# A change to a kernel

A Trainium2 kernel in raw Bass. Each change is traced through the code before it is run; then its result is given, and at the end why.

## The inputs

From the reference program:

~~~python
D_MODEL = 1024
BATCH = 1
SEQ = 512
DEPTH = 1
CHUNK = 64
N_META = 16
PAD = CHUNK - N_META
A_KDIM = 128
A_HEADS = D_MODEL // A_KDIM
A_FDIM = A_HEADS * A_KDIM
A_WIDTH = D_MODEL // 2
A_VDIM = A_WIDTH // A_HEADS
POOL_WINDOWS = (2, 4, 8, 16)
B_GROUPS = 4
B_WIDTH = D_MODEL // 2
B_GDIM = B_WIDTH // B_GROUPS
N_BRANCH = 2
SPLITS = (A_FDIM, 2 * A_FDIM, 2 * A_FDIM + A_WIDTH, 2 * A_FDIM + 2 * A_WIDTH,
          2 * A_FDIM + 2 * A_WIDTH + B_WIDTH, 2 * A_FDIM + 2 * A_WIDTH + B_WIDTH + D_MODEL)
IN_COLS = 2 * A_FDIM + 2 * A_WIDTH + B_WIDTH + N_BRANCH * D_MODEL
D_FF = ((8 * D_MODEL // 3 + 127) // 128) * 128
CONV_W = 3
EPS = 1e-6
DEPTH_2 = 2
HEAD_DIM = 64
N_Q_HEADS = 12
N_KV_HEADS_A = 4
N_MEM_HEADS = 4
N_MEM = 256
MIX_WIDTH = (N_Q_HEADS + N_MEM_HEADS) * HEAD_DIM
W_IN_A = (N_Q_HEADS + 2 * N_KV_HEADS_A + N_MEM_HEADS) * HEAD_DIM
W_IN_B = (3 * N_Q_HEADS + N_MEM_HEADS) * HEAD_DIM
WINDOW = 128
BLOCK = 128
GRID_W = 64
NA_ROWS_MAX = 8
NA_COLS = 16
def setup_inputs(seed=0):
    out = dict(first_inputs(seed))
    for name, value in second_inputs(seed + 1).items():
        if name != "x":
            out[name + "_2"] = value
    return out
def setup_inputs(seed=0):
    import zlib
    import numpy as np
    out = dict(_drawn_inputs(seed))
    spreads = {}
    factors = {'b_f': 8.0,
     'head_norm_g': 2.733,
     'conv_b': 8.0,
     'norm_mix_2': 6.479,
     'norm_ffn_2': 2.726,
     'norm_mem_2': 8.0,
     'norm_final_2': 2.875,
     'sink_a_2': 4.831}
    for name, (base, spread) in spreads.items():
        noise = np.random.default_rng([zlib.crc32(name.encode()), seed]).standard_normal(out[name].shape)
        drawn = base * np.exp(spread * noise) if base else spread * noise
        out[name] = __import__('jax').numpy.asarray(drawn.astype(out[name].dtype))
    for name, factor in factors.items():
        out[name] = (out[name] * factor).astype(out[name].dtype)
    return out
~~~

## The kernel

This version passes the check below. Parts that the changes do not touch are left out, as marked.

~~~python
from contextlib import ExitStack
import concourse.bass as bass
from concourse import mybir
from concourse.alu_op_type import AluOpType as ALU
ACT = mybir.ActivationFunctionType
AX = mybir.AxisListType
F32 = mybir.dt.float32
F32R = mybir.dt.float32r
U8 = mybir.dt.uint8
P = 128
D = 1024
KD = D // P
SEQ = 512
META = 16
T1 = META + SEQ
HALF = T1 // 2
CONV = SEQ + 4
QLO = T1 - CONV
EPS = 1e-6
HEADS = D // P
KEYS = META + SEQ // 2
# ... lines 22 to 24 left out
CHUNKS = SEQ // P
# ... lines 26 to 32 left out
QH = 12
KVA = 4
MH = 4
AH = QH + MH
NMEM = 256
# ... lines 38 to 42 left out
UNIT = KD * P
def columns():
    at, n = {}, 0
# ... lines 46 to 48 left out
        at[name] = n
# ... lines 50 to 53 left out
    at, n = {}, 0
    for name, width in (("ident", P), ("ones", P), ("eps", 1), ("slopes", QH), ("pair_ones", P), ("restart", T1),
                        ("first_counts", 64)):
        at[name] = n
# ... lines 58 to 60 left out
def build(nc, t):
    pc, cc = columns(), constant_columns()
    ctx = ExitStack()
    with ctx:
        def sem(name):
            return ctx.enter_context(nc.semaphore(name))
        fixed = [(nc.sbuf_usable_end - nc.sbuf_bytes_remaining + 31) // 32 * 32]
        def sb(at, name, shape, dt=F32):
            size = 1 if dt == U8 else 4
            for n in shape[1:]:
                size *= n
            x = nc.alloc_sbuf_tensor_at(name, shape, dt, offset=at[0])
            at[0] += (size + 31) // 32 * 32
            return x
        par = sb(fixed, "par", [P, pc["all"]])
# ... lines 76 to 80 left out
        stat = sb(fixed, "stat", [P, 13, 6])
# ... lines 82 to 89 left out
        H = sb(fixed, "H", [P, KD, T1])
        z_hi = sb(fixed, "z_hi", [P, KD, T1], F32R)
        z_lo = sb(fixed, "z_lo", [P, KD, T1], F32R)
        region = fixed[0]
        at = [region]
        qf = sb(at, "qf", [P, 2 * HEADS, T1])
# ... lines 96 to 99 left out
        V = sb(at, "V", [P, CHUNKS, WIDTH])
        V0 = sb(at, "V0", [META, WIDTH])
# ... lines 102 to 112 stand in the diff
        rstd = sb(at, "rstd", [P, T1])
        sig = sb(at, "sig", [P, T1])
        row_scale = rstd
# ... lines 116 to 118 left out
        at = [scratch + 5 * 4 * T1]
        zt = [sb(at, f"zt{i}", [P, T1]) for i in range(2)]
        ta = sb(at, "ta", [P, T1])
        tb = sb(at, "tb", [P, T1])
        at = [region + 2 * HEADS * 4 * T1]
        mix_hi = sb(at, "mix_hi", [P, KD, T1], F32R)
        mix_lo = sb(at, "mix_lo", [P, KD, T1], F32R)
        at = [region]
# ... lines 127 to 137 left out
        at = [k_lo_unused]
# ... lines 139 to 146 left out
        at = [scratch + 5 * 4 * T1]
# ... lines 148 to 157 left out
        at = [region]
# ... lines 159 to 172 left out
        at = [fixed[0] - 2 * 4 * KD * T1]
        ls_third = sb(at, "ls2", [P, 4, 3 * P])
        last_bias = sb(at, "bias2", [P, 3 * NMEM])
        bias = [(first_bias, sb([(spare_bias, early_con)[l]], f"bias1_{l}", [P, 3 * NMEM]), last_bias)
# ... lines 177 to 181 left out
        at = [scratch]
# ... lines 183 to 199 left out
        ps = [ctx.enter_context(nc.psum_tensor(f"ps{i}", [P, 2, 512], F32)) for i in range(4)]
        def out528(i):
            return ps[i][:, :, 0:HALF]
        def out516(i):
            return ps[i][:, :, 0:CONV // 2]
        def late(x):
            return x[:, QLO:T1]
        def two(x):
            return x.rearrange("p (b n) -> p b n", b=2)
        masks = all_masks[:, 0:LEVELS * P].rearrange("p (g l b) -> p g l b", g=2, l=LEVELS)
        meta_mask = all_masks[0:META, LEVELS * P + 2:]
        ident = con[:, cc["ident"]:cc["ident"] + P]
# ... lines 212 to 215 left out
        def vec(name, i=0):
            return par[:, bass.ds(pc[name] + i, 1)]
# ... lines 218 to 235 left out
        def last_keys():
            return chunked(kk[:, KEYS:], 2)[:, :, ::-1]
        def chunked(x, n):
            return x.rearrange("p (c t) -> p c t", c=n)
        x_loaded = [sem(f"x_loaded{c}") for c in range(CHUNKS)]
        ident_loaded, meta_loaded, par_loaded = sem("ident_loaded"), sem("meta_loaded"), sem("par_loaded")
        const_loaded, late_loaded = sem("const_loaded"), sem("late")
        w_loaded = [sem("w_loaded0"), sem("w_loaded1")]
        hi_done = sem("hi_done")
# ... lines 245 to 256 stand in the diff
        mx = stage("mx", "clear", "ln", "scan", "sub", "exp", "mul_r", "mul_l", "k", "kd_sub", "kd_exp", "log_k", "less", "qe_exp",
                   "qe", "turn", "score_read", "kdt", "meta", "states", "vh", "o", "o_read")
        oas = stage("oa", "sq", "inv", "scaled", "z", "hi", "lo", "last_lo", "pin_lo", "sum")
        brs = stage("br", "sig", "a", "mixed", "hi", "lo")
# ... lines 261 to 267 left out
        def rounds(prefix, *counts, start={}):
            sems = stage(prefix, *counts[0])
            base, out = {n: start.get(n, 0) for n in sems}, []
            for c in counts:
                out.append(Round(sems, dict(base)))
# ... lines 273 to 280 stand in the diff
        n2, norm_a0, norm_f0, norm_a1, norm_f1 = rounds("late", late_counts, twice, late_counts,
                                                             {**late_counts, "z": KD}, late_counts)
        norm_a, norm_f = (norm_a0, norm_a1), (norm_f0, norm_f1)
        fin_x = sem("fin_x")
        ffn_counts = {"conv": 6 * FH, "sig": 2 * FH, "si": 2 * FH, "g": 2 * FH, "hi": 2 * FH, "lo": 2 * FH}
        f1, *ffn2 = rounds("ffn", ffn_counts, {**ffn_counts, "conv": 0}, {**ffn_counts, "conv": 0})
        masks_ready = sem("masks_ready")
        mem_loaded, mem_step, mem_turned = sem("mem_loaded"), sem("mem_step"), sem("mem_turned")
        mem_hi, mem_lo = sem("mem_hi"), sem("mem_lo")
        mem_keys, mem_values = sem("mem_keys"), sem("mem_values")
        att_counts = {"mk_hi": 1, "mk_lo": 1, "scaled": 10, "q_hi": 10, "q_lo": 10, "va": 1, "vd": 1, "v23": 1, "s": 4 * AH, "ls": 4 * AH, "neg": AH, "exp": 4 * AH, "t": 4 * AH,
# ... lines 292 to 296 left out
        ones_set = sem("ones_set")
        rpb_loaded = [sem(f"rpb_loaded{i}") for i in range(3)]
        att_loaded, out_sent = sem("att_loaded"), sem("out_sent")
# ... lines 300 to 311 left out
        UNITS, WIDTHS = {}, []
        for name, count, width in STREAM:
            UNITS[name] = len(WIDTHS)
            WIDTHS += [width] * count
        FREED, so_far = {}, (0, 0)
# ... lines 317 to 328 left out
        def shaped(tokens, x):
            return two(x[:, 0:CONV]) if tokens == CONV else x[:, 0:tokens]
        def z_tile(x, k, tokens):
            return late(x[:, k, :]) if tokens == CONV else x[:, k, 0:tokens]
# ... lines 333 to 337 left out
        def turned_blocks(x):
            return ((blocked(x)[:, 1:], slice(0, 7)), (blocked(x)[:, 0:1], slice(7, 8)))
# ... lines 340 to 349 stand in the diff
            return ps[2 + k % 4 // 2][:, k % 2, k // 4 * NMEM:(k // 4 + 1) * NMEM]
        def ls(r, b):
# ... lines 352 to 370 left out
        HALF_SEQ, DONE = SEQ // 2, (KD - 1) * P
# ... lines 372 to 384 left out
        def head_steps(eng, step, first=0):
# ... lines 386 to 409 left out
        def cols(w, c0, kt=KD, k0=0, width=P):
            return w[k0 * P:(k0 + kt) * P, bass.ds(c0, width)].rearrange("(k p) c -> p k c", p=P)
        def turn_of(level):
            return level + 1 if level <= 3 else level + 3
        @block.sync
        def _(sp):
            sp.dma_start(con[:, 0:P], t["constants"][:, 0:P]).then_inc(ident_loaded, 16)
# ... lines 417 to 423 stand in the diff
                  .then_inc(w_loaded[s], 16)
            w_in = t["w_in"][0]
            n = UNITS["qf"]
            load(n, 0, cols(w_in, 0))
            load(n + 1, 1, cols(w_in, D))
            sp.dma_start(con[:, P:], t["constants"][:, P:]).then_inc(const_loaded, 16)
            with sp.Fori(0, HEADS - 1) as h:
                load(n + 2 * h + 2, 0, cols(w_in, h * P + P))
                load(n + 2 * h + 3, 1, cols(w_in, h * P + (D + P)))
            sp.dma_start(mask_rows[:, :], t["level_masks"]).then_inc(late_loaded, 16)
            sp.dma_start(pool_w[:, :, :], t["w_pool"][0].rearrange("g c d -> c g d")).then_inc(late_loaded, 16)
            for i in range(4):
                load(UNITS["v"] + i, i % 2, cols(w_in, 2 * D, 2, 2 * i, 512), 2, 512)
            for first, c0 in ((0, 2 * D + 2 * WIDTH), (4, 2 * D + WIDTH)):
                with sp.Fori(0, 2) as i:
                    n = UNITS["pinog"] + first + 2 * i
                    load(n, 0, cols(w_in, i * (2 * P) + c0))
# ... lines 441 to 451 left out
            def ffn(tag, w_up, w_down):
                for b, half in enumerate("ab"):
                    if tag == "" and b == 1:
                        sp.wait_ge(used, UNITS["up_a"] + 2)
# ... lines 456 to 513 left out
            for c in range(CHUNKS):
                sp.wait_ge(last[("out_dve", "out_pool")[c % 2]], c // 2 + 1)
                sp.wait_ge(last["out_act"], c + 1)
                sp.dma_start(t["out"][0, c * P:(c + 1) * P, :], out_rows[:, c, :]).then_inc(out_sent, 16)
            sp.wait_ge(out_sent, 16 * CHUNKS)
        @block.gpsimd
        def _(pool):
            for s, count in ((lo_done, 2), (used, 2), (ps_free[0], 1), (ps_free[1], 1), (mx["scan"], 1),
                             (mx["turn"], 1), (mx["score_read"], 2), (mx["o"], 1), (mx["o_read"], 1),
                             (brs["mixed"], 2), (brs["lo"], 2), (f1["lo"], 1)):
# ... lines 524 to 536 stand in the diff
            pool.memset(pool_b[:, :], 0.0).then_inc(pools["step"], 1)
            steps = 3
            for g, w in enumerate(WINDOWS):
                pool.wait_ge(ps_free[g % 2], FREED["pinog"][g % 2] + 2 + g // 2)
# ... lines 541 to 592 left out
            for l in range(2):
# ... lines 594 to 596 left out
                def biases(h, g, r):
# ... lines 598 to 603 left out
                    else:
# ... lines 605 to 612 left out
                        x.then_inc(s["bias"], 1)
                biases(0, 0, 0)
                biases(1, 0, 1)
                pool.wait_ge(used, UNITS[f"out{l}"] + 2)
# ... lines 617 to 620 left out
            for half in range(2):
                c = 2 * half + 1
                pool.wait_ge(last["inv"], 6 * half + 6)
                done = (DONE, 4 * P)[half]
# ... lines 625 to 627 left out
        def _(act):
            def split_hi(n, s, width=UNIT):
                act.wait_ge(w_loaded[s], (n - s) * 8 + 16)
                act.wait_ge(used, n + 1)
                act.activation(w_hi[s][:, 0:width], raw[s][:, 0:width], ACT.Copy).then_inc(hi_done, 1)
            act.preload_act_table_set("sqrt_and_others")
            act.wait_ge(n1["clear"], 1)
            act.wait_ge(meta_loaded, 16)
            act.activation(meta_square[:, :], meta_rows[:, :], ACT.Square, accum_out=stat[0:META, 6, 0:1])\
# ... lines 637 to 669 stand in the diff
                act.wait_ge(*s.at("inv", 1))
                act.activation(stat[0:width, 1, 0:n], stat[0:width, 0, 0:n], ACT.Sqrt).then_inc(s["root"], 1)
            def late_root(s, tokens):
                n, width = pieces(tokens)
                act.wait_ge(*s.at("inv", 1))
                act.activation(stat[0:width, 1, 0:n], stat[0:width, 0, 0:n], ACT.Sqrt).then_inc(s["root"], 1)
            def late_scale(s, tokens, into=row_scale):
                act.wait_ge(*s.at("wide", 1))
                act.activation(shaped(tokens, into), psv(tokens, 3), ACT.Copy).then_inc(s["copied"], 1)
            n = UNITS["qf"]
            def qf_step(h):
                split_hi(n + 2 * h + 2, 0)
                act.wait_ge(used, n + 2 * h + 3)
                act.activation(two(late(sig)), out516(0), ACT.Sigmoid).then_inc(qs["sig"], 1)
                split_hi(n + 2 * h + 3, 1)
# ... lines 685 to 692 stand in the diff
                               bias=lbc[:, 0, h:h + 1]).then_inc(mx["ln"], 1)
            def log_keys(h):
                act.wait_ge(mx["sub"], LEVELS * h)
                act.wait_ge(mx["k"], h + 1)
                act.activation(B[:, 0:KEYS], kk[:, 0:KEYS], ACT.Ln, bias=tiny[:, :])
                act.activation(chunked(B[:, KEYS:], 2), last_keys(), ACT.Ln, bias=tiny[:, :]).then_inc(mx["log_k"], 1)
            n = UNITS["v"]
            act.preload_act_table_set("natural_log_exp_and_others")
            act.wait_ge(lb_step, 3)
            act.activation(lbc[:, 2:4, :], lbc[:, 0:2, :], ACT.Exp).then_inc(lb_step, 1)
            split_hi(n + 2, 0)
            act.wait_ge(lb_step, 10)
            act.wait_ge(ps_free[1], FREED["v"][1] + 1)
            logarithms(0)
            log_keys(0)
            split_hi(n + 3, 1)
            split_hi(n + 4, 0)
            act.wait_ge(used, n + 6)
            act.activation(V0[:, :], ps[1][0:META, 0, :], ACT.Copy).then_inc(ps_free[1], 1)
            act.activation(V[:, 0:2, :], ps[2][:, :, :], ACT.Copy).then_inc(vs["act"], 1)
            split_hi(n + 5, 1)
            n = UNITS["pinog"]
            with act.Fori(0, 2) as i:
                for s in range(2):
                    split_hi(n + 2 * i + s + 2, s)
                    act.wait_ge(used, n + 2 * i + s + 3)
                    act.activation(two(pin[:, 2 * i + s, PADC:]), out528(s), ACT.Copy).then_inc(ps_free[s], 1)
# ... lines 720 to 729 left out
            for j in range(4):
# ... lines 731 to 734 left out
                act.wait_ge(used, n + j + 7)
# ... lines 736 to 784 left out
            def squared(p):
# ... lines 786 to 815 left out
            def residual_squares(name, tokens, sems, g=None, g2=None, order=None):
                n, freed = UNITS[name], FREED[name]
                def one(m, s, width):
                    if sems:
                        act.wait_ge(ps_free[s], freed[s] + 2 + m // 2)
                        hi, x, square = z_tile(z_hi, m, tokens), h_tile(tokens, m), sq[s][:, 0:tokens]
                        if order:
                            z, x = (ur, vr)[s][:, 0:tokens], natural(x)
                            if m >= 2:
                                act.wait_ge(*sems.at("z_lo", m - 1))
                            for to, blocks in turned_blocks(z):
                                done = act.activation(to, x[:, blocks], ACT.Identity, scale=g(m))
                            done.then_inc(sems["z"], 1)
                            act.wait_ge(*sems.at("z", m + 1))
                            act.activation(hi, z, ACT.Copy).then_inc(sems["z_hi"], 1)
                            for to, blocks in turned_blocks(square):
                                done = act.activation(to, x[:, blocks], ACT.Square)
                            done.then_inc(sems["sq"], 1)
                        else:
                            if g:
                                act.activation(hi, x, ACT.Identity, scale=g(m)).then_inc(sems["z_hi"], 1)
                            act.activation(square, x, ACT.Square).then_inc(sems["sq"], 1)
                        if g2:
                            act.activation((ur, vr)[s][:, 0:tokens], x, ACT.Square, scale=g2(m))\
                               .then_inc(sems["sq"], 1)
# ... lines 841 to 894 left out
            def last_squares():
# ... lines 896 to 917 left out
                for half in range(2):
# ... lines 919 to 927 left out
                    for i in range(2):
                        c = 2 * half + i
                        if c == 3:
                            act.activation(out_rows[:, c, 4 * P:DONE], out_rows[:, c, 4 * P:DONE], ACT.Identity,
                                           scale=last_scale(c))
# ... lines 933 to 973 left out
            def layer(l):
                n, freed = UNITS[f"qk{l}"], FREED[f"qk{l}"]
                queries, keys, s = 6, (2, 6)[l], atts[l]
                def rounded_heads(m):
# ... lines 978 to 983 left out
                    if l and (m < queries or m >= queries + keys):
                        for to, of in TURNED:
                            done = act.activation(hi[:, :, to], tile[:, :, of], ACT.Copy)
                    else:
                        done = act.activation(hi, tile, ACT.Copy)
# ... lines 989 to 1023 left out
                def exps(h, r, memory, blocks):
                    for b in blocks:
                        lo, width = span(memory, b, l)
                        act.activation(ls(r, b)[:, lo:lo + width], ls(r, b)[:, lo:lo + width], ACT.Exp,
                                       bias=neg_max[r][:, b:b + 1])\
# ... lines 1029 to 1037 left out
                def step(h, r, n_, g):
# ... lines 1039 to 1044 left out
                    if mid:
                        act.wait_ge(*s.at("neg", h))
                        if l == 0 and not memory:
                            act.activation(sink_exp[(r + 2) % 3][:, :], neg_max[(r + 2) % 3][:, :], ACT.Exp,
                                           bias=vec("sink", h - 1))
# ... lines 1050 to 1080 left out
        def _(dve):
            def split_lo(n, s, width=UNIT):
                dve.wait_ge(hi_done, n + 1)
                dve.tensor_tensor(w_lo[s][:, 0:width], raw[s][:, 0:width], w_hi[s][:, 0:width].bitcast(F32),
                                  ALU.subtract).then_inc(lo_done, 1)
# ... lines 1086 to 1140 stand in the diff
            dve.tensor_tensor(lbc[:, 2, :], lb0, lb1, ALU.max).then_inc(lb_step, 1)
            dve.wait_ge(lb_step, 1)
            dve.tensor_tensor(lbc[:, 0, :], lb0, lbc[:, 2, :], ALU.subtract).then_inc(lb_step, 1)
            dve.tensor_tensor(lbc[:, 1, :], lb1, lbc[:, 2, :], ALU.subtract).then_inc(lb_step, 1)
            def norm_inverse(s, tokens):
                n, width = pieces(tokens)
                v, root, y, yy, f, better = (stat[0:width, i, 0:n] for i in range(6))
                dve.wait_ge(*s.at("sum", 1))
                dve.tensor_scalar(v, ps[2][0:width, 0, 0:n], 1.0 / D, EPS, ALU.mult, ALU.add).then_inc(s["inv"], 1)
                dve.wait_ge(*s.at("root", 1))
                dve.reciprocal(y, root).then_inc(s["inv"], 1)
                dve.wait_ge(*s.at("inv", 2))
                dve.tensor_tensor(yy, y, y, ALU.mult).then_inc(s["inv"], 1)
                dve.wait_ge(*s.at("inv", 3))
                dve.tensor_tensor(f, yy, v, ALU.mult).then_inc(s["inv"], 1)
                dve.wait_ge(*s.at("inv", 4))
                dve.tensor_scalar(f, f, -0.5, 1.5, ALU.mult, ALU.add).then_inc(s["inv"], 1)
                dve.wait_ge(*s.at("inv", 5))
                dve.tensor_tensor(better, y, f, ALU.mult).then_inc(s["inv"], 1)
                dve.wait_ge(*s.at("wide", 1))
# ... lines 1161 to 1165 left out
            def late_inverse(s, tokens, row=0, done=1, roots=1):
                n, width = pieces(tokens)
                v, root, y, yy, f, better = (stat[0:width, row + i, 0:n] for i in range(6))
                dve.wait_ge(*s.at("root", roots))
                dve.reciprocal(y, root).then_inc(s["inv"], 1)
                dve.wait_ge(*s.at("inv", done + 1))
                dve.tensor_tensor(yy, y, y, ALU.mult).then_inc(s["inv"], 1)
                dve.wait_ge(*s.at("inv", done + 2))
                dve.tensor_tensor(f, yy, v, ALU.mult).then_inc(s["inv"], 1)
                dve.wait_ge(*s.at("inv", done + 3))
                dve.tensor_scalar(f, f, -0.5, 1.5, ALU.mult, ALU.add).then_inc(s["inv"], 1)
# ... lines 1177 to 1183 stand in the diff
                split_lo(n + 2 * h + 3, 1)
            def scan(h):
                dve.wait_ge(mx["ln"], h + 1)
                dve.tensor_tensor_scan(A[:, :], restart, lf[:, :], 0.0, ALU.mult, ALU.add).then_inc(mx["scan"], 1)
            def keys(h):
# ... lines 1189 to 1191 left out
                dve.tensor_scalar(kk[:, 0:KEYS], qf[:, 2 * h + 1, 0:KEYS], lbc[:, 2, h:h + 1], lbc[:, 1, h:h + 1],
# ... lines 1193 to 1195 left out
            def less_decay(h):
                dve.wait_ge(mx["scan"], h + 2)
                dve.wait_ge(mx["log_k"], h + 1)
                dve.tensor_tensor(B[:, :], B[:, :], A[:, :], ALU.subtract).then_inc(mx["less"], 1)
# ... lines 1200 to 1274 left out
            def head(h):
# ... lines 1276 to 1307 left out
                for g in range(2):
                    pair = slice(g * 2 * P, (g + 1) * 2 * P)
# ... lines 1310 to 1402 left out
                    dve.wait_ge(*sems.at("sq", done + 1))
# ... lines 1404 to 1413 left out
                            dve.wait_ge(*sems.at("z_hi", m + 1))
                            if order_out:
                                dve.tensor_tensor(lo, (ur, vr)[s][:, 0:tokens], hi, ALU.subtract)\
                                   .then_inc(sems["z_lo"], 1)
                            else:
                                dve.scalar_tensor_tensor(lo, h_tile(tokens, m), g(m), hi, ALU.mult, ALU.subtract)\
                                   .then_inc(sems["z_lo"], 1)
# ... lines 1421 to 1451 left out
                    dve.tensor_tensor(stat[:, 11, 0:4], stat[:, 5, 0:4], stat[:, 5, 0:4], ALU.mult).then_inc(s["inv"], 1)
# ... lines 1453 to 1508 left out
                    dve.tensor_tensor(tile, tile, ps[1][:, half, 0:HALF_SEQ], ALU.add).then_inc(last["add"], 1)
# ... lines 1510 to 1516 left out
                    dve.tensor_scalar(v.rearrange("p (b o) -> p b o", o=1), ps[0][:, :, half:half + 1], 1.0 / D, EPS, ALU.mult, ALU.add).then_inc(last["inv"], 1)
# ... lines 1518 to 1520 left out
                    dve.tensor_tensor(yy, y, y, ALU.mult).then_inc(last["inv"], 1)
                    dve.wait_ge(last["inv"], done + 3)
                    dve.tensor_tensor(f, yy, v, ALU.mult).then_inc(last["inv"], 1)
                    dve.wait_ge(last["inv"], done + 4)
                    dve.tensor_scalar(f, f, -0.5, 1.5, ALU.mult, ALU.add).then_inc(last["inv"], 1)
                    dve.wait_ge(last["inv"], done + 5)
                    dve.tensor_tensor(better, y, f, ALU.mult).then_inc(last["inv"], 1)
# ... lines 1528 to 1601 left out
            def layer(l):
# ... lines 1603 to 1605 left out
                def scaled(m):
                    s_, pair = m % 2, m // 2
# ... lines 1608 to 1612 left out
                def rest_heads(m):
# ... lines 1614 to 1621 left out
                    if l and (m < first_key or m >= first_key + keys):
                        for to, of in TURNED:
                            done = dve.tensor_tensor(lo[:, :, to], tile[:, :, of], hi[:, :, to].bitcast(F32), ALU.subtract)
                    else:
                        done = dve.tensor_tensor(lo, tile, hi.bitcast(F32), ALU.subtract)
# ... lines 1627 to 1701 left out
                def step(h, r, n_, g):
                    banded, front, back, done = n_ < QH, n_ < AH, 2 <= n_ < AH + 2, n_ >= 3
# ... lines 1704 to 1714 left out
                    if done:
                        y = chunked(y_bank(r), 4)
                        sums, total = y[:, :, HD:VS], row_sum[r][:, :].rearrange("p (c o) -> p c o", o=1)
                        factor = rsum[r][:, :].rearrange("p (c o) -> p c o", o=1)
# ... lines 1719 to 1750 left out
                for half in range((1, 2)[l]):
                    count, width = ((2, KVA * HD), (4, 384))[l]
                    final = half == (0, 1)[l]
                    for i in range(count):
                        m = count * half + i
                        first = 8 * i // count
# ... lines 1757 to 1779 left out
        def _(pe):
# ... lines 1781 to 1794 left out
            def outs528(i):
                return [(ps[i][:, b, 0:HALF], b * HALF, HALF) for b in range(2)]
# ... lines 1797 to 1805 stand in the diff
                            outs = outs_of(s)
                        else:
                            outs = outs528(s) if tokens == T1 else [(ps[s][:, 0, 0:tokens], 0, tokens)]
                        if tile_ready:
                            pe.wait_ge(lo_done, n + 2 * i + s + 3)
                            for k in range(kt):
                                if s == 0:
                                    tile_ready(k)
                                x = products(s, k, 0, hi[:, k, :], lo[:, k, :], outs, k == 0, k == kt - 1)
                                if in_unit and s == 1 and k == 3:
                                    in_unit()
                        else:
                            pe.wait_ge(hi_done, n + 2 * i + s + 1)
                            for k in range(kt):
                                rounded(s, k, 0, hi[:, k, :], lo[:, k, :], outs, k == 0)
                            pe.wait_ge(lo_done, n + 2 * i + s + 3)
                            for k in range(kt):
                                x = rest(s, k, 0, hi[:, k, :], outs, k == kt - 1)
                        x.then_inc(used, 1)
                        if after_unit and tile_ready and s == 0:
                            after_unit()
                if tile_ready:
# ... lines 1828 to 1879 stand in the diff
                pe.wait_ge(*s.at("acc", KD + 1))
# ... lines 1881 to 1884 left out
            def norm_spread(s, tokens, row=5, done=6, bank=0):
                n, width = pieces(tokens)
                pe.wait_ge(*s.at("inv", done))
                for c in range(n):
                    b, lo = divmod(c * width, CONV // 2) if tokens == CONV else (bank, c * width)
# ... lines 1890 to 1905 stand in the diff
                pe.wait_ge(lo_done, n + i + 3)
                s = i % 2
                def value_products(into):
                    for kk_ in range(2):
                        k = 2 * i + kk_
                        for zz, ww, a, b in ((z_hi, w_hi, k == 0, False), (z_lo, w_hi, False, False),
                                             (z_hi, w_lo, False, k == KD - 1)):
# ... lines 1913 to 1919 left out
                value_products([(ps[1], 0, 0)]).then_inc(used, 1)
# ... lines 1921 to 2394 left out
    par = np.zeros((P, pc["all"]), np.float32)
# ... lines 2396 to 2436 left out
~~~

## The check

Each version is built for the chip and then run in the instruction-level simulator with its race detector on. The run must end, and the outputs must be finite and agree with the reference within bounds. A version can fail by a data race, a semaphore race, a deadlock, NaN or inf, wrong values, a read of memory that it has not written, or a refusal by the build. The simulator fills memory that was never written with NaN and refuses most reads of bytes that still belong to an earlier tile.

## Change 1, to the kernel above

~~~diff
--- before.py
+++ after.py
@@ -102,11 +102,13 @@
         scratch = at[0]
         at = [first_rows]
         x_rows = sb(at, "x_rows", [P, CHUNKS, D])
-        z_rows = sb(at, "z_rows", [P, CHUNKS, D])
+        zx_hi = sb(at, "zx_hi", [P, KD, T1], F32R)
+        zx_lo = sb(at, "zx_lo", [P, KD, T1], F32R)
         z_meta = sb(at, "z_meta", [P, KD, META])
         meta_rows = sb(at, "meta_rows", [META, D])
         meta_square = sb(at, "meta_square", [META, D])
         assert at[0] <= scratch
+        x_square = sb([scratch], "x_square", [P, D])
         at = [scratch]
         sq = [sb(at, f"sq{i}", [P, T1]) for i in range(2)]
         acc = sb(at, "acc", [P, T1])
@@ -245,12 +247,12 @@
         lo_done = sem("lo_done")
         used = sem("used")
         ps_free = [sem(f"ps_free{i}") for i in range(2)]
-        x_turned, meta_turned = sem("x_turned"), sem("meta_turned")
-        x_copied, meta_copied = sem("x_copied"), sem("meta_copied")
+        meta_turned, meta_copied = sem("meta_turned"), sem("meta_copied")
+        x_copied = {"act": sem("x_copied_act"), "dve": sem("x_copied_dve")}
         lb_step = sem("lb_step")
         def stage(prefix, *names):
             return {n: sem(f"{prefix}_{n}") for n in names}
-        qs = stage("qf", "sig")
+        qs = stage("qf", "sig", "q", "f", "f_sig")
         og_sig = sem("og_sig")
         vs = stage("v", "act", "dve", "exchange", "backward")
         pools = stage("pool", "step", "ready", "sum", "free")
@@ -273,8 +275,9 @@
                 for n in sems:
                     base[n] += c[n]
             return out
-        n1 = stage("first", "clear", "sq", "inv", "root", "rows_pool", "rows_act", "rows_dve", "meta_wide", "meta_z",
-                   "turned", "hi", "lo")
+        n1 = stage("first", "clear", "sq", "inv", "root", "meta_z", "turned", "hi", "lo", "wide", "factor", "scaled",
+                   "scaled_hi", "scaled_lo")
+        RAW_HEADS = 3
         late_counts = {"z": 0, "z_hi": KD, "z_lo": KD, "sq": KD, "acc": KD + 1, "sum": 1, "root": 1, "inv": 6, "wide": 1,
                        "copied": 1}
         twice = {**late_counts, "sq": 2 * KD, "acc": 2 * KD + 2, "root": 2, "inv": 15, "wide": 2}
@@ -340,10 +343,12 @@
         def banks(i):
             return (ps[1][:, 1, :], ps[2][:, 0, :], ps[2][:, 1, :])[i % 3]
         def z_bank(k):
-            i, b = ((1, 0), (1, 1), (2, 0), (2, 1), (3, 0), (3, 1), (1, 0), (1, 1))[k]
+            i, b = ((2, 0), (2, 1), (3, 0), (3, 1), (1, 0), (1, 1), (2, 0), (2, 1))[k]
             return ps[i][:, b, :]
-        def x_bank(c):
-            return ps[(0, 2, 3, 2)[c]]
+        COPIES = {"act": (0, 1, 4, 7), "dve": (5, 2, 3, 6)}
+        def x_copies(k):
+            who = "act" if k in COPIES["act"] else "dve"
+            return x_copied[who], COPIES[who].index(k) + 1
         def first_scale(column, rows=P):
             return stat[0:rows, 5, column:column + 1]
         def turned_memory(k):
@@ -417,7 +422,8 @@
             sp.dma_start(meta_rows[:, :], t["meta_tokens"]).then_inc(meta_loaded, 16)
             for c in range(CHUNKS):
                 sp.dma_start(x_rows[:, c, :], t["x"][0, c * P:(c + 1) * P, :]).then_inc(x_loaded[c], 16)
-            sp.dma_start(par[:, :], t["parameters"]).then_inc(par_loaded, 16)
+                if c == 1:
+                    sp.dma_start(par[:, :], t["parameters"]).then_inc(par_loaded, 16)
             def load(n, s, src, kt=KD, width=P):
                 sp.wait_ge(lo_done, n + 1)
                 sp.dma_start(raw[s][:, 0:kt * width].rearrange("p (k c) -> p k c", k=kt), src)\
@@ -524,13 +530,15 @@
                 pool.nop().then_inc(s, count)
             for name, count in ATT_START.items():
                 pool.nop().then_inc(atts[0][name], count)
-            for c in range(3):
-                lo = 0 if c < 2 else D // 2
-                if c != 1:
-                    pool.wait_ge(n1["inv"], (6, 0, 12)[c])
-                pool.tensor_scalar(z_rows[:, c, lo:], x_rows[:, c, lo:], first_scale(c + 1), 1.0, ALU.mult, ALU.mult)\
-                    .then_inc(n1["rows_pool"], 1)
+            pool.wait_ge(n1["factor"], 2)
+            pool.wait_ge(meta_copied, 1)
+            for k in range(KD):
+                pool.wait_ge(*x_copies(k))
+                if k >= 2:
+                    pool.wait_ge(n1["scaled_lo"], k - 1)
+                pool.tensor_tensor(zt[k % 2][:, :], H[:, k, :], row_scale[:, :], ALU.mult).then_inc(n1["scaled"], 1)
             pool.wait_ge(const_loaded, 16)
+            pool.wait_ge(used, UNITS["qf"] + 2 * RAW_HEADS + 2)
             pool.memset(pin[:, :, 0:PADC], 0.0).then_inc(pools["step"], 1)
             pool.wait_ge(masks_ready, 1)
             pool.memset(pool_a[:, :], 0.0).then_inc(pools["step"], 1)
@@ -637,33 +645,38 @@
                .then_inc(n1["sq"], 1)
             def row_squares(c):
                 act.wait_ge(x_loaded[c], 16)
-                act.activation(z_rows[:, c, :], x_rows[:, c, :], ACT.Square, accum_out=stat[:, 6, c + 1:c + 2])\
+                act.activation(x_square[:, :], x_rows[:, c, :], ACT.Square, accum_out=stat[:, 6, c + 1:c + 2])\
                    .then_inc(n1["sq"], 1)
-            def row_root(first, count, done):
-                act.wait_ge(n1["inv"], done + 1)
-                act.activation(stat[:, 1, first:first + count], stat[:, 0, first:first + count], ACT.Sqrt)\
-                   .then_inc(n1["root"], 1)
+            def x_copy(k):
+                act.wait_ge(n1["lo"], k + 2)
+                act.activation(H[:, k, META:], z_bank(k), ACT.Copy).then_inc(x_copied["act"], 1)
             row_squares(0)
             act.wait_ge(meta_turned, 1)
-            act.activation(H[:, :, 0:META], ps[3][:, 0, 0:KD * META].rearrange("p (k t) -> p k t", k=KD), ACT.Copy)\
+            act.activation(H[:, :, 0:META], ps[0][:, 1, 0:KD * META].rearrange("p (k t) -> p k t", k=KD), ACT.Copy)\
                .then_inc(meta_copied, 1)
-            row_squares(1)
-            row_root(0, 3, 0)
-            row_squares(2)
-            row_squares(3)
-            row_root(3, 2, 6)
-            split_hi(0, 0)
-            act.wait_ge(n1["inv"], 12)
-            act.activation(z_rows[:, 2, 0:D // 2], x_rows[:, 2, 0:D // 2], ACT.Identity, scale=first_scale(3))\
-               .then_inc(n1["rows_act"], 1)
-            act.wait_ge(n1["meta_z"], 2)
-            act.activation(z_hi[:, :, 0:META], z_meta[:, :, :], ACT.Copy).then_inc(n1["hi"], 1)
+            for c in range(1, CHUNKS):
+                act.wait_ge(n1["sq"], c + 1)
+                row_squares(c)
+            act.wait_ge(n1["meta_z"], 1)
+            act.activation(zx_hi[:, :, 0:META], z_meta[:, :, :], ACT.Copy).then_inc(n1["hi"], 1)
             act.wait_ge(par_loaded, 16)
             for k in range(KD):
                 act.wait_ge(n1["turned"], k + 1)
-                act.activation(z_hi[:, k, META:], z_bank(k), ACT.Identity, scale=vec("norm1", k))\
+                act.activation(zx_hi[:, k, META:], z_bank(k), ACT.Identity, scale=vec("norm1", k))\
                    .then_inc(n1["hi"], 1)
+                if k == 0:
+                    split_hi(0, 0)
+                elif k == 1:
+                    act.wait_ge(n1["inv"], 1)
+                    act.activation(stat[:, 1, 0:5], stat[:, 0, 0:5], ACT.Sqrt).then_inc(n1["root"], 1)
+                elif k in (2, 3):
+                    x_copy(k - 2)
+            x_copy(4)
             split_hi(1, 1)
+            x_copy(7)
+            act.wait_ge(n1["wide"], 1)
+            act.activation(row_scale[:, 0:KEYS + P], ps[3][:, 0, 0:KEYS + P], ACT.Copy).then_inc(n1["factor"], 1)
+            act.activation(row_scale[:, KEYS + P:], ps[3][:, 1, 0:P], ACT.Copy).then_inc(n1["factor"], 1)
             act.wait_ge(const_loaded, 16)
             def norm_act(s, tokens):
                 n, width = pieces(tokens)
@@ -685,8 +698,28 @@
                 act.wait_ge(used, n + 2 * h + 4)
                 act.activation(two(qf[:, 2 * h + 1, :]), out528(1), ACT.Sigmoid, bias=vec("b_f", h))\
                    .then_inc(ps_free[1], 1)
-            with act.Fori(0, HEADS) as h:
-                qf_step(h)
+            def raw_step(h):
+                def scaled_tile(k):
+                    act.wait_ge(n1["scaled"], k + 1)
+                    act.activation(z_hi[:, k, :], zt[k % 2][:, :], ACT.Identity, scale=vec("norm1", k))\
+                       .then_inc(n1["scaled_hi"], 1)
+                split_hi(n + 2 * h + 2, 0)
+                act.wait_ge(qs["q"], 2 * h + 1)
+                act.activation(late(sig), late(qf[:, 2 * h, :]), ACT.Sigmoid).then_inc(qs["sig"], 1)
+                for k in range(4 * h - 2, 4 * h):
+                    if 0 <= k < KD:
+                        scaled_tile(k)
+                split_hi(n + 2 * h + 3, 1)
+                act.wait_ge(qs["f"], h + 1)
+                act.activation(qf[:, 2 * h + 1, :], qf[:, 2 * h + 1, :], ACT.Sigmoid, bias=vec("b_f", h))\
+                   .then_inc(qs["f_sig"], 1)
+                for k in range(4 * h, 4 * h + 2):
+                    if 0 <= k < KD:
+                        scaled_tile(k)
+            for h in range(RAW_HEADS):
+                raw_step(h)
+            with act.Fori(0, HEADS - RAW_HEADS) as h:
+                qf_step(h + RAW_HEADS)
             def logarithms(h):
                 act.wait_ge(mx["scan"], h + 1)
                 act.activation(lf[:, :], qf[:, 2 * h + 1, :], ACT.Ln, scale=lbc[:, 1, h:h + 1],
@@ -1086,55 +1119,45 @@
             dve.memset(stat[:, 6, 0:1], 1.0).then_inc(n1["clear"], 1)
             dve.memset(minus[:, :], -1.0)
             dve.memset(tiny[:, :], 1e-37)
-            def copied(c):
-                dve.wait_ge(x_turned, c + 1)
-                dve.tensor_copy(H[:, :, META + c * P:META + (c + 1) * P],
-                                x_bank(c)[:, :, :].rearrange("p b (k t) -> p (b k) t", k=4))\
-                   .then_inc(x_copied, 1)
-            def row_inverse(first, count, done, squared):
-                v, root, y, yy, f, better = (stat[:, i, first:first + count] for i in range(6))
-                dve.wait_ge(n1["sq"], squared)
-                dve.tensor_scalar(v, stat[:, 6, first:first + count], 1.0 / D, EPS, ALU.mult, ALU.add)\
-                   .then_inc(n1["inv"], 1)
-                dve.wait_ge(n1["root"], 1 + done // 6)
+            def x_copy(k):
+                dve.tensor_copy(H[:, k, META:], z_bank(k)).then_inc(x_copied["dve"], 1)
+            def row_inverse():
+                v, root, y, yy, f, better = (stat[:, i, 0:5] for i in range(6))
+                dve.wait_ge(n1["root"], 1)
                 dve.reciprocal(y, root).then_inc(n1["inv"], 1)
-                dve.wait_ge(n1["inv"], done + 2)
+                dve.wait_ge(n1["inv"], 2)
                 dve.tensor_tensor(yy, y, y, ALU.mult).then_inc(n1["inv"], 1)
-                dve.wait_ge(n1["inv"], done + 3)
+                dve.wait_ge(n1["inv"], 3)
                 dve.tensor_tensor(f, yy, v, ALU.mult).then_inc(n1["inv"], 1)
-                dve.wait_ge(n1["inv"], done + 4)
+                dve.wait_ge(n1["inv"], 4)
                 dve.tensor_scalar(f, f, -0.5, 1.5, ALU.mult, ALU.add).then_inc(n1["inv"], 1)
-                dve.wait_ge(n1["inv"], done + 5)
+                dve.wait_ge(n1["inv"], 5)
                 dve.tensor_tensor(better, y, f, ALU.mult).then_inc(n1["inv"], 1)
-            row_inverse(0, 3, 0, 3)
-            copied(0)
-            dve.wait_ge(n1["meta_wide"], 1)
             dve.wait_ge(meta_copied, 1)
+            dve.wait_ge(par_loaded, 16)
             dve.tensor_tensor(z_meta[:, :, :], H[:, :, 0:META],
-                              ps[0][:, 0, 0:META].rearrange("p (o t) -> p o t", o=1).to_broadcast([P, KD, META]),
-                              ALU.mult).then_inc(n1["meta_z"], 1)
-            dve.wait_ge(par_loaded, 16)
-            dve.wait_ge(n1["meta_z"], 1)
-            dve.tensor_tensor(z_meta[:, :, :], z_meta[:, :, :],
                               par[:, pc["norm1"]:pc["norm1"] + KD].rearrange("p (k o) -> p k o", o=1)
                                  .to_broadcast([P, KD, META]), ALU.mult).then_inc(n1["meta_z"], 1)
-            row_inverse(3, 2, 6, 5)
-            dve.wait_ge(n1["inv"], 12)
-            for lo in (0, D // 2):
-                dve.tensor_scalar(z_rows[:, 3, lo:lo + D // 2], x_rows[:, 3, lo:lo + D // 2], first_scale(4), 1.0,
-                                  ALU.mult, ALU.mult).then_inc(n1["rows_dve"], 1)
-            split_lo(0, 0)
             dve.wait_ge(n1["hi"], 1)
-            dve.tensor_tensor(z_lo[:, :, 0:META], z_meta[:, :, :], z_hi[:, :, 0:META].bitcast(F32), ALU.subtract)\
+            dve.tensor_tensor(zx_lo[:, :, 0:META], z_meta[:, :, :], zx_hi[:, :, 0:META].bitcast(F32), ALU.subtract)\
                .then_inc(n1["lo"], 1)
             for k in range(KD):
+                if k == 1:
+                    dve.wait_ge(n1["sq"], 5)
+                    dve.tensor_scalar(stat[:, 0, 0:5], stat[:, 6, 0:5], 1.0 / D, EPS, ALU.mult, ALU.add)\
+                       .then_inc(n1["inv"], 1)
+                    split_lo(0, 0)
+                elif k == 3:
+                    row_inverse()
                 dve.wait_ge(n1["hi"], k + 2)
-                dve.scalar_tensor_tensor(z_lo[:, k, META:], z_bank(k), vec("norm1", k),
-                                         z_hi[:, k, META:].bitcast(F32), ALU.mult, ALU.subtract)\
+                dve.scalar_tensor_tensor(zx_lo[:, k, META:], z_bank(k), vec("norm1", k),
+                                         zx_hi[:, k, META:].bitcast(F32), ALU.mult, ALU.subtract)\
                    .then_inc(n1["lo"], 1)
+            x_copy(5)
             split_lo(1, 1)
-            for c in range(1, CHUNKS):
-                copied(c)
+            x_copy(2)
+            x_copy(3)
+            x_copy(6)
             dve.wait_ge(const_loaded, 16)
             lb0 = par[:, pc["lb0"]:pc["lb0"] + 8]
             lb1 = par[:, pc["lb1"]:pc["lb1"] + 8]
@@ -1177,7 +1200,29 @@
                 dve.wait_ge(*s.at("inv", done + 4))
                 dve.tensor_tensor(better, y, f, ALU.mult).then_inc(s["inv"], 1)
             n = UNITS["qf"]
-            with dve.Fori(0, HEADS) as h:
+            dve.wait_ge(n1["factor"], 2)
+            for h in range(RAW_HEADS):
+                def scaled_tile(k):
+                    dve.wait_ge(n1["scaled_hi"], k + 1)
+                    dve.scalar_tensor_tensor(z_lo[:, k, :], zt[k % 2][:, :], vec("norm1", k),
+                                             z_hi[:, k, :].bitcast(F32), ALU.mult, ALU.subtract)\
+                       .then_inc(n1["scaled_lo"], 1)
+                query = late(qf[:, 2 * h, :])
+                dve.wait_ge(used, n + 2 * h + 3)
+                dve.tensor_tensor(two(query), out516(0), two(row_scale[:, QLO:]), ALU.mult).then_inc(qs["q"], 1)
+                split_lo(n + 2 * h + 2, 0)
+                dve.wait_ge(qs["sig"], h + 1)
+                dve.tensor_tensor(query, query, late(sig), ALU.mult).then_inc(qs["q"], 1)
+                for k in range(4 * h - 2, 4 * h):
+                    if 0 <= k < KD:
+                        scaled_tile(k)
+                dve.wait_ge(used, n + 2 * h + 4)
+                dve.tensor_tensor(two(qf[:, 2 * h + 1, :]), out528(1), two(row_scale[:, :]), ALU.mult).then_inc(qs["f"], 1)
+                split_lo(n + 2 * h + 3, 1)
+                for k in range(4 * h, 4 * h + 2):
+                    if 0 <= k < KD:
+                        scaled_tile(k)
+            with dve.Fori(RAW_HEADS, HEADS) as h:
                 split_lo(n + 2 * h + 2, 0)
                 dve.wait_ge(qs["sig"], h + 1)
                 dve.tensor_tensor(two(late(qf[:, 2 * h, :])), out516(0), two(late(sig)), ALU.mult).then_inc(ps_free[0], 1)
@@ -1797,9 +1842,10 @@
             def outs516(i):
                 return [(ps[i][:, b, 0:CONV // 2], QLO + b * CONV // 2, CONV // 2) for b in range(2)]
             def gemm(name, tokens, count, hi, lo, kt=KD, tile_ready=None, outs_of=None, after_unit=None, in_unit=None,
-                     wide=0):
+                     wide=0, first=0):
                 n, freed = UNITS[name], FREED[name]
                 def pair(i, tile_ready, outs_of=outs_of):
+                    i = i + first
                     for s in range(2):
                         pe.wait_ge(ps_free[s], freed[s] + 1 + i)
                         if outs_of:
@@ -1828,52 +1874,33 @@
                     pair(0, tile_ready, None if wide else outs_of)
                     for i in range(1, wide):
                         pair(i, None, None)
-                    first = max(wide, 1)
-                    with pe.Fori(0, count - first) as i:
-                        pair(i + first, None)
+                    with pe.Fori(0, count - max(wide, 1)) as i:
+                        pair(i + max(wide, 1), None)
                 else:
                     with pe.Fori(0, count) as i:
                         pair(i, None)
             def late_tile(s):
                 return lambda k: pe.wait_ge(*s.at("z_lo", k + 1))
-            def x_turn(c):
-                for k in range(KD):
-                    x = pe.transpose(x_bank(c)[:, k // 4, k % 4 * P:(k % 4 + 1) * P],
-                                     x_rows[:, c, k * P:(k + 1) * P], ident)
-                x.then_inc(x_turned, 1)
             def z_turn(k, c):
-                return pe.transpose(z_bank(k)[:, c * P:(c + 1) * P], z_rows[:, c, k * P:(k + 1) * P], ident)
+                return pe.transpose(z_bank(k)[:, c * P:(c + 1) * P], x_rows[:, c, k * P:(k + 1) * P], ident)
             pe.wait_ge(ident_loaded, 16)
             pe.wait_ge(meta_loaded, 16)
             for k in range(KD):
-                x = pe.transpose(ps[3][:, 0, k * META:(k + 1) * META], meta_rows[:, k * P:(k + 1) * P],
+                x = pe.transpose(ps[0][:, 1, k * META:(k + 1) * META], meta_rows[:, k * P:(k + 1) * P],
                                  ident[0:META, 0:META])
             x.then_inc(meta_turned, 1)
-            pe.wait_ge(x_loaded[0], 16)
-            x_turn(0)
-            pe.wait_ge(n1["inv"], 6)
-            pe.wait_ge(x_copied, 1)
-            pe.matmul(ps[0][:, 0, 0:META], first_scale(0, META).to_broadcast([META, P]), ident[0:META, 0:META],
-                      start=True, stop=True).then_inc(n1["meta_wide"], 1)
-            pe.wait_ge(meta_copied, 1)
-            for c in range(2):
-                pe.wait_ge(n1["rows_pool"], c + 1)
+            for c in range(CHUNKS):
+                pe.wait_ge(x_loaded[c], 16)
                 for k in range(6):
-                    z_turn(k, c)
-            for k in range(6):
-                if k == 0:
-                    pe.wait_ge(n1["rows_act"], 1)
-                elif k == 4:
-                    pe.wait_ge(n1["rows_pool"], 3)
-                if k % 4 == 0:
-                    pe.wait_ge(n1["rows_dve"], 1 + k // 4)
-                z_turn(k, 2)
-                z_turn(k, 3).then_inc(n1["turned"], 1)
+                    x = z_turn(k, c)
+                    if c == CHUNKS - 1:
+                        x.then_inc(n1["turned"], 1)
             def first_tile(k):
                 pe.wait_ge(n1["lo"], k + 2)
-                if k in (1, 2):
+                if k in (3, 4):
+                    pe.wait_ge(*x_copies(k - 3))
                     for c in range(CHUNKS):
-                        x = z_turn(k + 5, c)
+                        x = z_turn(k + 3, c)
                     x.then_inc(n1["turned"], 1)
             def norm_sum(s, tokens):
                 n, width = pieces(tokens)
@@ -1890,16 +1917,30 @@
                     x = pe.matmul(ps[3][:, b, lo:lo + width], stat[0:width, row, c:c + 1].to_broadcast([width, P]),
                                   ident[0:width, 0:width], start=True, stop=True)
                 x.then_inc(s["wide"], 1)
-            def turn_two():
-                x_turn(1)
-                x_turn(2)
-            def turn_last():
-                pe.wait_ge(x_copied, 2)
-                x_turn(3)
-            gemm("qf", T1, HEADS, z_hi, z_lo, KD, first_tile, lambda s: (outs516, outs528)[s](s), turn_two, turn_last)
+            def factors():
+                pe.wait_ge(n1["inv"], 6)
+                pe.wait_ge(*x_copies(2))
+                pe.wait_ge(*x_copies(3))
+                pe.matmul(ps[3][:, 0, 0:META], first_scale(0, META).to_broadcast([META, P]), ident[0:META, 0:META],
+                          start=True, stop=True)
+                for c in range(CHUNKS):
+                    b, lo = divmod(META + c * P, KEYS + P)
+                    x = pe.matmul(ps[3][:, b, lo:lo + P], first_scale(c + 1).to_broadcast([P, P]), ident,
+                                  start=True, stop=True)
+                x.then_inc(n1["wide"], 1)
+            def qf_outs(s):
+                return (outs516, outs528)[s](s)
+            def first_outs(s):
+                if s:
+                    pe.wait_ge(*x_copies(4))
+                    pe.wait_ge(*x_copies(5))
+                return qf_outs(s)
+            pe.wait_ge(meta_copied, 1)
+            gemm("qf", T1, RAW_HEADS, zx_hi, zx_lo, KD, first_tile, first_outs, None, factors)
+            gemm("qf", T1, HEADS - RAW_HEADS, z_hi, z_lo, KD, lambda k: pe.wait_ge(n1["scaled_lo"], k + 1), qf_outs,
+                 first=RAW_HEADS)
             uses = [HEADS, HEADS]
             pe.wait_ge(const_loaded, 16)
-            pe.wait_ge(x_copied, 4)
             n = UNITS["v"]
             into = [(ps[2], 0, META), (ps[2], 1, META + P), (ps[3], 0, META + 2 * P), (ps[3], 1, META + 3 * P)]
             for i in range(4):
~~~

### Trace

1. Hunks in order.
 - Memory: `z_rows` goes; `zx_hi`, `zx_lo` [P,8,528] and `x_square` [P,1024] at `scratch` come in.
 - Semaphores: `x_turned` goes, `x_copied` becomes two, `qs` gains q, f, f_sig, and `n1` gets new names; `RAW_HEADS = 3`.
 - `z_bank` is rotated to ps2, ps3, ps1, ps2. `COPIES` divides the copies into `H`.
 - sync: `par` is loaded after chunk 1.
 - gpsimd: the row scaling is replaced by `zt = H * row_scale`; a `used` wait precedes the `pin` memset.
 - scalar: new squares, tile rounding, copies, row_scale, and `raw_step` for heads 0 to 2.
 - vector: one `row_inverse`, copies, and a raw loop for heads 0 to 2; the old loop starts at 3.
 - tensor: `first=` in `gemm`, raw `x_rows` transposed, `factors`, and two `gemm("qf", ...)` calls.

2. Memory. Each zx tile is 8*528*4 = 16896 bytes, in place of one 16384-byte `z_rows`. Growth is 17408 bytes, checked by `assert at[0] <= scratch`; `first_rows` is in a left-out line, so the total cannot be formed. `x_square` takes 4096 bytes at `scratch`. `sq0` and `sq1` take 4224 there, and `rstd` starts after `acc`, at 6336. Does `x_square` reach `row_scale`? No. `zt` begins at 10560, past `sig`. Whether `qf` tiles 0 to 5 lie under zx depends on left-out lines.

3. Squares. `clear` is 1 before the meta square. `sq` is 1 after meta and 2 after chunk 0; chunk c waits for `c + 1`, so `x_square` is rewritten only after the previous square ends. The vector wait for 5 covers all columns. `inv` runs 1 (variance), then root, then 2 to 6, each dependent vector operation behind its wait. The Trainium skill's VectorE page says that same-engine read-after-write needs such a wait, and the waits 2, 3, 4 and 5 supply it.

4. First tiles. The tensor engine fills banks k = 0 to 5 over four chunks and gives `turned` 1 to 6 on chunk 3. ACT raises `hi` to 1 for meta, then k+2. DVE raises `lo` likewise, after `hi` k+2. Do two engines touch one PSUM bank together? ACT `x_copy(0)` waits for `lo` 2, `x_copy(1)` for 3, `x_copy(4)` for 6 and `x_copy(7)` for 9, so each follows DVE's read. DVE's copies of 5, 2, 3, 6 follow its own reads of those banks, which followed ACT's. Copies 4 and 5 may overlap, but on ps1 banks 0 and 1. This closes.

5. Bank reuse. At k=3 `first_tile` waits for `lo` 5 and `x_copied_act` 1, then refills ps2 bank 0 with tile 6. At k=4 it waits for `lo` 6 and act 2, then refills bank 1 with tile 7. Unit 0 writes ps0, whose bank 1 held meta; `pe.wait_ge(meta_copied, 1)` precedes it. Unit 1 writes ps1 after act 3 and dve 1, which are copies 4 and 5.

6. Does the start lock up? ACT at k=1 waits for `inv` 1. DVE gives it after `sq` 5, already issued, then needs `hi_done` 1, which ACT gave at k=0. DVE's `row_inverse` at k=3 needs `root` 1, given at ACT's k=1. ACT's k=6 needs `turned` 7, which needs `lo` 5 and copy 0, both available. `split_hi(1, 1)` needs `used` 2, the initial count. Unit 0 needs `lo_done` 3 = 2 + 1, unit 1 needs 4. No cycle.

7. `factors` runs in unit 1 at k=3. It waits for `inv` 6 and dve copies 2 and 3, which free ps3. Meta takes columns 0:16; chunks begin at 16, 144, 272, and `divmod(400, 400)` = (1, 0). ACT copies 0:400 and 0:128, exactly 528 columns. `wide` 1 leads to `factor` 2. Then `used` becomes 4 after unit 1.

8. Scaled tiles. The pool writes `zt[k % 2]` and for k>=2 waits for `scaled_lo` k-1. ACT and DVE take tiles 0,1 in h=0, 2 to 5 in h=1, and 6,7 in h=2. All eight are covered, and DVE reads after `scaled_hi`.

9. Raw results of head 0. `used` 3 lets DVE run `dve.tensor_tensor(two(query), out516(0), ...).then_inc(qs["q"], 1)`. ACT's `sig` waits for q 1 and DVE's product for sig 1, giving q 2. `used` 4 lets DVE run the f product with `.then_inc(qs["f"], 1)`, then ACT's sigmoid gives `f_sig` 1. Values are scaled before the nonlinearities, as needed. Each reader of ps0 and ps1 is in DVE here.

10. Who tells the tensor engine that ps0 and ps1 are free? The old loops did so with `.then_inc(ps_free[0], 1)` on the DVE query product and `.then_inc(ps_free[1], 1)` on ACT's sigmoid. Those two remain only in `dve.Fori(RAW_HEADS, HEADS)` and in `qf_step(h + RAW_HEADS)`. In the raw loops the increments go to q, sig, f, f_sig, hi_done, lo_done, scaled_hi and scaled_lo. None goes to `ps_free`.

11. What does PE ask for? `pair` keeps `pe.wait_ge(ps_free[s], freed[s] + 1 + i)`. The gpsimd block raises each `ps_free` by 1 at the start. Could `FREED["qf"]` be low enough? Its computation is left out, but `so_far` starts at (0, 0) and `qf` supplies units 0 and 1. Other waits, such as `freed[s] + 2 + m // 2`, mean "result taken" with the initial 1 included, so the base is 0. i=0 needs 1 and passes. The first gemm then runs `pe.Fori(0, 2)` with `pair(i + 1, None)`: i=1 needs `ps_free[0]` >= 2 and it is 1.

12. Can a later instruction raise it? ACT in `raw_step(1)` waits for `hi_done`'s prerequisite `used` >= 3 for unit 3 and q 3, and `split_hi(4, 0)` for `used` 5. DVE at h=1 waits for `used` 5 before its product. `used` stays 4, since PE stands before unit 2. The pool reaches its wait for `used` 8 before any later work. The heads that still raise `ps_free` come after all of these. So the engines wait for ever. Correction to the ACT wording: the first ACT wait in `raw_step(1)` is `split_hi(4, 0)`, needing `used` 5; it stops there.

13. Remaining: the second gemm uses i=3 onward and would want `ps_free` 4, missing three increments again. Its hi and lo counts (`lo_done` 9 for unit 6) and `scaled_lo` 8 agree. ps2 and ps3 reuse by `v` is ordered through copies, `scaled`, `scaled_hi` and `scaled_lo`.

14. Weighing: banks, copies, norm scale and scaled tiles close. The lost `ps_free` increments are certain on every schedule and stop PE at the second head's first unit, before any output exists. A space refusal or an overlap under `first_rows` is only possible. The forecast is a deadlock.

Verdict before the run: it deadlocks (chance of passing: 4 in 100).

### Result

The version deadlocked.

~~~text
DeadlockException: Deadlock detected!
simulate(): machine quiescent with 22 timeline(s) still parked — deadlock:
  core 0 I-1349: parked on SemWait { wait: SyncWait { sync_type: semaphore, id: 113, ant_name: Some("used"), wait_mode: sem_ge_imm, wait_value: Some(5), wait_reg: None }, receive_overhead_ns: 8 }
  core 0 I-14339: parked on SemWait { wait: SyncWait { sync_type: semaphore, id: 112, ant_name: Some("lo_done"), wait_mode: sem_ge_reg, wait_value: None, wait_reg: Some("SP_tmp_199") }, receive_overhead_ns: 0 }
  core 0 I-14470: parked on SemWait { wait: SyncWait { sync_type: semaphore, id: 114, ant_name: Some("ps_free0"), wait_mode: sem_ge_reg, wait_value: None, wait_reg: Some("PE_tmp_6951") }, receive_overhead_ns: 12 }
  core 0 I-3669: parked on SemWait { wait: SyncWait { sync_type: semaphore, id: 113, ant_name: Some("used"), wait_mode: sem_ge_imm, wait_value: Some(5), wait_reg: None }, receive_overhead_ns: 7 }
[cut]
~~~

## Trying a fix

Steps 10 to 12 found it: I-14470 is PE parked on `ps_free0`, while I-1349 and I-3669 wait for `used` 5. The raw loops must give one `ps_free[0]` and one `ps_free[1]` increment per head, as the old loops did.

~~~diff
--- before.py
+++ after.py
@@ -705,5 +705,5 @@
                        .then_inc(n1["scaled_hi"], 1)
                 split_hi(n + 2 * h + 2, 0)
-                act.wait_ge(qs["q"], 2 * h + 1)
+                act.wait_ge(qs["q"], h + 1)
                 act.activation(late(sig), late(qf[:, 2 * h, :]), ACT.Sigmoid).then_inc(qs["sig"], 1)
                 for k in range(4 * h - 2, 4 * h):
@@ -713,5 +713,5 @@
                 act.wait_ge(qs["f"], h + 1)
                 act.activation(qf[:, 2 * h + 1, :], qf[:, 2 * h + 1, :], ACT.Sigmoid, bias=vec("b_f", h))\
-                   .then_inc(qs["f_sig"], 1)
+                   .then_inc(ps_free[1], 1)
                 for k in range(4 * h, 4 * h + 2):
                     if 0 <= k < KD:
@@ -1213,5 +1213,5 @@
                 split_lo(n + 2 * h + 2, 0)
                 dve.wait_ge(qs["sig"], h + 1)
-                dve.tensor_tensor(query, query, late(sig), ALU.mult).then_inc(qs["q"], 1)
+                dve.tensor_tensor(query, query, late(sig), ALU.mult).then_inc(ps_free[0], 1)
                 for k in range(4 * h - 2, 4 * h):
                     if 0 <= k < KD:
~~~

Each raw head now frees both accumulators after its last product and sigmoid, so the second gemm finds `ps_free` at 4 and the total of eight per semaphore is restored. `q` rises once per head, hence the new wait `h + 1`; no printed line waits for `f_sig`. The PE wait also orders the rewriting of `sig`. The remaining risk is a fault hidden behind the stop, chiefly an overlap resting on `first_rows`, or a value or race fault later. Chance of passing: 84 in 100.

The patched version passed the check.

The pass confirms the missing increments and shows no second fault in the simulator; the patched version was not run on a chip. The patch cures the deadlock but adds more order than the accumulators need: the last readers of `ps[0]` and `ps[1]` are the two scaling products, yet PE also waits for the gating product and ACT's sigmoid. The wait for the gating product also orders the product's read of `sig` before ACT rewrites `sig` for the next head. `f_sig` is left unused. No other printed place needs mending.

## Why change 1 failed

The rule comes from the code: a wait for at least a count needs increments that add up to its threshold, and PE's threshold in `pair` grows by one with each pair. Before the change, the query product and the sigmoid in the loops over all `HEADS` supplied one increment per head. A chip would hang too; the Trainium skill's "Debugging Trainium Hangs" page lists unsatisfiable semaphore waits among the causes.

The trace in hindsight. The forecast was right, and steps 10 and 11 decided it. Two details of step 12 are false. It says "ACT in `raw_step(1)` waits for `hi_done`'s prerequisite `used` >= 3 for unit 3". Unit 3 is split in `raw_step(0)` and needs `used` 4; the step's own correction then names the right stop. It also says that the pool reaches its wait for `used` 8. The pool stops earlier: at k=4 it waits for `scaled_lo` 3, and head 0 finishes only tiles 0 and 1, so `scaled_lo` stays at 2. The forecast depends on neither. Step 11 inferred the base of `FREED["qf"]` from left-out code, and the failing run bears it out. Step 2's doubts about space and overlap are settled as far as the check reaches: the failing version was already built, and the patched version passed with the same memory layout.

To carry over. When some iterations of a loop are peeled off and rewritten, list every semaphore increment of the old body and find its counterpart in the new one, then compare the counts with waits left unchanged on other engines, here PE's `ps_free` threshold that grows with each pair.
